# Evacuation of the transposed merged rows from PSUM by the scalar and vector engines, ahead of the output projection

A Trainium2 kernel in raw Bass, reviewed for correctness before it was run.

## The reference

~~~python
import jax, jax.numpy as jnp
from jax import lax
import numpy as np
D_MODEL = 2048
BATCH = 1
SEQ = 256
DEPTH = 1
N_HEADS = 16
HEAD_DIM = 128
ATTN_WIDTH = N_HEADS * HEAD_DIM
MOBA_BLOCK = 256
MOBA_TOPK = 3
Q_CHUNK = 64
CONV_WIDTH = 1024
CONV_KERNEL = 31
D_FF = 5632
LN_EPS = 1e-5
DN_ALPHA = (2 * DEPTH) ** 0.25
DN_BETA = (8 * DEPTH) ** -0.25
IN_SPLITS = [ATTN_WIDTH, ATTN_WIDTH, ATTN_WIDTH, 2 * CONV_WIDTH, D_MODEL, D_MODEL]
IN_COLS = sum(IN_SPLITS)
kernel_name = "moba_conformer_gated_hybrid_deepnorm"
def alibi_slopes():
    return jnp.asarray(np.array([2.0 ** (-8.0 * (h + 1) / N_HEADS) for h in range(N_HEADS)], dtype=np.float32))
def layer_norm(x, g, b):
    xf = x.astype(jnp.float32)
    mu = jnp.mean(xf, -1, keepdims=True)
    var = jnp.mean(jnp.square(xf - mu), -1, keepdims=True)
    return ((xf - mu) * lax.rsqrt(var + LN_EPS)).astype(x.dtype) * g + b
def swiglu(x, wg, wu, wd):
    return (jax.nn.silu(x @ wg) * (x @ wu)) @ wd
def moba_attention(q, k, v):
    B, H, S, Dh = q.shape
    L = MOBA_BLOCK
    nb = -(-S // L)
    pad = ((0, 0), (0, 0), (0, nb * L - S), (0, 0))
    kp = jnp.pad(k, pad)
    vp = jnp.pad(v, pad)
    k_blk = kp.reshape(B, H, nb, L, Dh)
    v_blk = vp.reshape(B, H, nb, L, Dh)
    k_mean = jnp.mean(k_blk.astype(jnp.float32), axis=3)
    q_blk = jnp.arange(S) // L
    gate = jnp.einsum('bhsd,bhnd->bhsn', q.astype(jnp.float32), k_mean)
    past = jnp.arange(nb)[None, :] < q_blk[:, None]
    gate = jnp.where(past, gate, -jnp.inf)
    n_sel = min(MOBA_TOPK, nb)
    _, sel_idx = lax.top_k(gate, n_sel)
    sel_valid = jnp.arange(n_sel)[None, :] < q_blk[:, None]
    scale = HEAD_DIM ** -0.5
    slopes = alibi_slopes()
    sl4 = slopes.reshape(1, H, 1, 1)
    sl5 = slopes.reshape(1, H, 1, 1, 1)
    bi = jnp.arange(B)[:, None, None, None]
    hi = jnp.arange(H)[None, :, None, None]
    def chunk(c):
        t0 = c * Q_CHUNK
        t = t0 + jnp.arange(Q_CHUNK)
        q_c = lax.dynamic_slice_in_dim(q, t0, Q_CHUNK, axis=2)
        idx_c = lax.dynamic_slice_in_dim(sel_idx, t0, Q_CHUNK, axis=2)
        val_c = lax.dynamic_slice_in_dim(sel_valid, t0, Q_CHUNK, axis=0)
        k_sel = k_blk[bi, hi, idx_c]
        v_sel = v_blk[bi, hi, idx_c]
        s_sel = idx_c[..., None] * L + jnp.arange(L)
        sc_sel = jnp.einsum('bhqd,bhqnld->bhqnl', q_c, k_sel).astype(jnp.float32) * scale
        sc_sel = sc_sel - sl5 * (t[:, None, None] - s_sel).astype(jnp.float32)
        sc_sel = jnp.where(val_c[:, :, None], sc_sel, -jnp.inf)
        own0 = (t0 // L) * L
        k_own = lax.dynamic_slice_in_dim(kp, own0, L, axis=2)
        v_own = lax.dynamic_slice_in_dim(vp, own0, L, axis=2)
        s_own = own0 + jnp.arange(L)
        sc_own = jnp.einsum('bhqd,bhld->bhql', q_c, k_own).astype(jnp.float32) * scale
        sc_own = sc_own - sl4 * (t[:, None] - s_own[None, :]).astype(jnp.float32)
        sc_own = jnp.where(s_own[None, :] <= t[:, None], sc_own, -jnp.inf)
        scores = jnp.concatenate([sc_sel.reshape(B, H, Q_CHUNK, n_sel * L), sc_own], axis=-1)
        p = jax.nn.softmax(scores, axis=-1)
        p_sel = p[..., :n_sel * L].reshape(B, H, Q_CHUNK, n_sel, L).astype(v.dtype)
        p_own = p[..., n_sel * L:].astype(v.dtype)
        return (jnp.einsum('bhqnl,bhqnld->bhqd', p_sel, v_sel)
                + jnp.einsum('bhql,bhld->bhqd', p_own, v_own))
    outs = lax.map(chunk, jnp.arange(S // Q_CHUNK))
    return outs.transpose(1, 2, 0, 3, 4).reshape(B, H, S, Dh)
def conformer_conv(u, w_dw, b_dw, ln_g, ln_b, w_pw2):
    a, g = jnp.split(u, 2, axis=-1)
    h = a * jax.nn.sigmoid(g)
    h = lax.conv_general_dilated(h, w_dw, window_strides=(1,), padding=[(CONV_KERNEL - 1, 0)],
                                 dimension_numbers=('NWC', 'WIO', 'NWC'),
                                 feature_group_count=CONV_WIDTH) + b_dw
    h = jax.nn.silu(layer_norm(h, ln_g, ln_b))
    return h @ w_pw2
def token_mixer(h, w_in, conv_dw, conv_db, conv_ln_g, conv_ln_b, w_conv_out, w_attn_out, w_out):
    B, S, _ = h.shape
    z = h @ w_in
    q, k, v, u, ga, gc = jnp.split(z, list(np.cumsum(IN_SPLITS)[:-1]), axis=-1)
    to_heads = lambda t: t.reshape(B, S, N_HEADS, HEAD_DIM).transpose(0, 2, 1, 3)
    o = moba_attention(to_heads(q), to_heads(k), to_heads(v))
    y_attn = o.transpose(0, 2, 1, 3).reshape(B, S, ATTN_WIDTH) @ w_attn_out
    y_conv = conformer_conv(u, conv_dw, conv_db, conv_ln_g, conv_ln_b, w_conv_out)
    merged = jax.nn.sigmoid(ga) * y_attn + jax.nn.sigmoid(gc) * y_conv
    return merged @ w_out
def setup_inputs(seed: int = 0) -> dict:
    key = jax.random.key(seed)
    ks = jax.random.split(key, 24)
    f32 = jnp.float32
    nrm = lambda k, shape, s: jax.random.normal(k, shape, f32) * s
    gain = lambda k, n: 1.0 + nrm(k, (DEPTH, n), 0.02)
    bias = lambda k, n: nrm(k, (DEPTH, n), 0.02)
    return {
        "x": jax.random.normal(ks[0], (BATCH, SEQ, D_MODEL), f32),
        "ln1_g": gain(ks[1], D_MODEL), "ln1_b": bias(ks[2], D_MODEL),
        "ffn1_wg": nrm(ks[3], (DEPTH, D_MODEL, D_FF), D_MODEL ** -0.5),
        "ffn1_wu": nrm(ks[4], (DEPTH, D_MODEL, D_FF), D_MODEL ** -0.5),
        "ffn1_wd": nrm(ks[5], (DEPTH, D_FF, D_MODEL), DN_BETA * D_FF ** -0.5),
        "w_in": nrm(ks[6], (DEPTH, D_MODEL, IN_COLS), D_MODEL ** -0.5),
        "conv_dw": nrm(ks[7], (DEPTH, CONV_KERNEL, 1, CONV_WIDTH), CONV_KERNEL ** -0.5),
        "conv_db": bias(ks[8], CONV_WIDTH),
        "conv_ln_g": gain(ks[9], CONV_WIDTH), "conv_ln_b": bias(ks[10], CONV_WIDTH),
        "w_conv_out": nrm(ks[11], (DEPTH, CONV_WIDTH, D_MODEL), DN_BETA * CONV_WIDTH ** -0.5),
        "w_attn_out": nrm(ks[12], (DEPTH, ATTN_WIDTH, D_MODEL), DN_BETA * ATTN_WIDTH ** -0.5),
        "w_out": nrm(ks[13], (DEPTH, D_MODEL, D_MODEL), DN_BETA * D_MODEL ** -0.5),
        "ln2_g": gain(ks[14], D_MODEL), "ln2_b": bias(ks[15], D_MODEL),
        "ffn2_wg": nrm(ks[16], (DEPTH, D_MODEL, D_FF), D_MODEL ** -0.5),
        "ffn2_wu": nrm(ks[17], (DEPTH, D_MODEL, D_FF), D_MODEL ** -0.5),
        "ffn2_wd": nrm(ks[18], (DEPTH, D_FF, D_MODEL), DN_BETA * D_FF ** -0.5),
        "ln3_g": gain(ks[19], D_MODEL), "ln3_b": bias(ks[20], D_MODEL),
    }
def reference(x, ln1_g, ln1_b, ffn1_wg, ffn1_wu, ffn1_wd, w_in, conv_dw, conv_db, conv_ln_g, conv_ln_b,
              w_conv_out, w_attn_out, w_out, ln2_g, ln2_b, ffn2_wg, ffn2_wu, ffn2_wd, ln3_g, ln3_b):
    h = x
    for l in range(DEPTH):
        h = layer_norm(DN_ALPHA * h + 0.5 * swiglu(h, ffn1_wg[l], ffn1_wu[l], ffn1_wd[l]), ln1_g[l], ln1_b[l])
        mix = token_mixer(h, w_in[l], conv_dw[l], conv_db[l], conv_ln_g[l], conv_ln_b[l],
                          w_conv_out[l], w_attn_out[l], w_out[l])
        h = layer_norm(DN_ALPHA * h + mix, ln2_g[l], ln2_b[l])
        h = layer_norm(DN_ALPHA * h + 0.5 * swiglu(h, ffn2_wg[l], ffn2_wu[l], ffn2_wd[l]), ln3_g[l], ln3_b[l])
    return h
_drawn_inputs = setup_inputs
def setup_inputs(seed=0):
    import zlib
    import numpy as np
    out = dict(_drawn_inputs(seed))
    spreads = {}
    factors = {'ln1_g': 2.681,
     'ln1_b': 2.69,
     'conv_db': 8.0,
     'conv_ln_g': 160.699,
     'conv_ln_b': 168.867,
     'ln2_g': 2.757,
     'ln2_b': 2.718,
     'ln3_g': 24.644,
     'ln3_b': 24.365}
    for name, (base, spread) in spreads.items():
        noise = np.random.default_rng([zlib.crc32(name.encode()), seed]).standard_normal(out[name].shape)
        drawn = base * np.exp(spread * noise) if base else spread * noise
        out[name] = __import__('jax').numpy.asarray(drawn.astype(out[name].dtype))
    for name, factor in factors.items():
        out[name] = (out[name] * factor).astype(out[name].dtype)
    return out
~~~

## The kernel before

This version failed with a data race:

~~~text
PsumBankConflict: PSUM bank conflict (core 0): DVE READ(tb) and the earlier Activation READ(tb) both use PSUM bank 4, partitions 0-31, and nothing orders them: the earlier instruction is Activation instruction #784 and engine DVE is only synchronized with Activation instructions through #783. Two engines may not access one 2048-byte PSUM bank within the same 32-partition quadrant at the same time, reads included and whether or not their bytes overlap (here partitions 0-127 on Activation and 0-127 on DVE): the bank is one single-ported RAM per partition and the hardware does not arbitrate. On trn2 the NEFF runs to completion and NRT reports TRAINIUM_NC_ERROR_TYPE_PSUM_COLLISION (NRT_EXEC_COMPLETED_WITH_ERR, code 1004), a colliding read can return corrupted data and a colliding Activation or DVE write is mostly dropped; measured for every pairing of a PE write, an Activation read or write and a DVE read or write in one block, clean across quadrants and across banks. Order the two with a semaphore wait, or put them on different banks. (neuron-cc's scheduler fences such pairs, in a pass concourse does not run; Tile serializes the accesses to each PSUM bank.)
Prior Instruction I-2903 : ACT Activation out=[dt.float32@raw_F_57_set:[[8192, 128], [1, 512]]] in=[dt.float32@tb_set:[[2048, 128], [1, 512]], 0, 1, 0] func=ActivationFunctionType.Copy  update:S[s_raw]++1
[cut]
~~~

Parts that the change does not touch are left out, as marked.

~~~python
from contextlib import ExitStack
import numpy as np
import concourse.bass as bass
from concourse import mybir
F32 = mybir.dt.float32
F32R = mybir.dt.float32r
ACT = mybir.ActivationFunctionType
ALU = mybir.AluOpType
AX_X = mybir.AxisListType.X
P = 128
D = 2048
T = 256
TT = T // P
FF = 5632
H = 16
DH = 128
CC = 1024
TAPS = 31
PAD = TAPS - 1
EPS = 1e-5
ALPHA = 2.0 ** 0.25
SCALE = DH ** -0.5
COLS = 512
UK = 2
UNIT = UK * COLS
RAW = 4
SPLIT = 8
SPLIT0 = 2
GROUP = 4
KD = D // P
UD = KD // UK
KF = FF // P
UF = KF // UK
KC = CC // P
UC = KC // UK
NFF = FF // COLS
ND = D // COLS
BLK = COLS // P
HG = 4
NG = H // HG
NORM_ORDER = ((0, 0), (0, 1), (1, 0), (1, 1), (0, 2), (0, 3), (1, 2), (1, 3))
SC = 3 * P
STEP = 32
QD = P // STEP
GK = 4
GW = GK * COLS
SLOTS = 6
MIX_SLOTS = 8
ALL_SLOTS = 11
RING = 4
PIECES = KD // GK
PLAIN = 8
A11, A21, A12, A22, S1, S2, S3, S4 = range(8)
BX, BY, BZ, BW = range(4)
PARTS = ((0, 0, 1), (0, 1, 2), (1, 0, 1), (1, 1, 2), (0, 2, 4), (1, 2, 4), (2, 0, 2), (2, 2, 4), (3, 0, 2), (3, 2, 4))
PARTED = 4
WARM = 10
FULL = ("P1a", "P1b", "D1", "D2", "P5a", "P5b", "P6a", "P3a", "P6b", "P3b", "P7a", "P7b", "D3", "P4a", "P2a", "P2b",
        "D4", "P4b")
FIRST = ("P1", "P5", "P2", "u1", "P6", "u3", "P7", "P3", "g1", "D3", "P4", "g3", "D4")
HALF_SOURCE = {"P1": "qa", "P5": "qa", "P6": "qa", "P4": "qa", "P7": "ra", "P3": "ua", "P2": "ga", "u1": "rb", "u3": "ub",
               "g1": "qb", "g3": "gb"}
FULL_LOADS = {"qa": "P4a", "qb": "P4b", "ra": "P7a", "D1": "D1", "ua": "P3a", "D2": "D2", "rb": "P7b", "ub": "P3b",
              "D3": "D3", "gb": "P2b", "ga": "P2a", "D4": "D4"}
FIRST_LOADS = {"qa": "P4", "ra": "P7", "ua": "P3", "ga": "u3", "rb": "u1", "ub": "u3", "qb": "g1", "D3": "D3", "gb": "g3",
               "D4": "D4"}
MIXING = ("P1a", "P1b", "Q1", "Q2", "P5a", "P5b", "P6a", "P3a", "P6b", "P3b", "P7a", "P7b", "Q3", "P4a", "P2a", "P2b",
          "P4b", "Q4")
MIXING_LOADS = {"qa": "P4a", "qb": "P4b", "ra": "P7a", "Q1": "Q1", "ua": "P3a", "Q2": "Q2", "rb": "P7b", "ub": "P3b",
                "Q3": "Q3", "ga": "P2a", "gb": "P2b", "Q4": "Q4"}
OUT_PAIR = ("P1a", "P1b", "P5a", "P5b", "P6a", "P3a", "P6b", "P3b", "P7a", "P7b", "P2a", "P2b", "P4a", "P4b")
OUT_LOADS = {"qa": "P4a", "qb": "P4b", "ra": "P7a", "rb": "P7b", "ua": "P3a", "ub": "P3b", "ga": "P2a", "gb": "P2b"}
WEIGHTS = {"qa": ("g", 0), "qb": ("g", 1), "ga": ("g", 2), "gb": ("g", 3), "ra": ("u", 0), "rb": ("u", 1), "ua": ("u", 2),
           "ub": ("u", 3)}
FULL_SUMS = ("T1a", "T3a", "T2a", "T2b", "T4b")
HALF_SUMS = (("T1", "T2", "T4"), ("T1", "T3", "T2", "T4"))
MIXING_SUMS = ("T1a", "T3a", "T2a", "T2b")
OUT_SUMS = ("T1a", "T1b", "T2a", "T2b")
OUT_PLAIN = (0, 3)
OUT_U, OUT_G = 1, 2
Q_COL, K_COL, V_COL, U_COL, GA_COL, GC_COL = 0, D, 2 * D, 3 * D, 3 * D + 2 * CC, 4 * D + 2 * CC
CONV_CHUNKS = (U_COL + CC, U_COL, U_COL + CC + COLS, U_COL + COLS)
BLOCK_CHUNKS = tuple((Q_COL + g * COLS, K_COL + g * COLS, V_COL + g * COLS) for g in range(NG)) + (
    (GA_COL + 2 * COLS, GA_COL, GA_COL + COLS), (GA_COL + 3 * COLS, GC_COL, GC_COL + COLS))
BLOCKS = len(BLOCK_CHUNKS)
GATE_CHUNKS = (GC_COL + 2 * COLS, GC_COL + 3 * COLS)
GATES = len(GATE_CHUNKS)
LAST_COLS = (slice(0, 2 * COLS), slice(2 * COLS, 3 * COLS), slice(3 * COLS, D))
HEADS_AT = (3, 4, 5, 6)
HEAD_TAPS = (0, 0, 0, 0, 2, 2, 3, 3, 3, 3)
BLOCK_TAPS = ((3, 3, 1, 1, 3, 1, 1, 1, 1, 1), *([HEAD_TAPS] * NG), (1, 1, 2, 2, 1, 2, 2, 2, 2, 2))
TAIL = ((9, 0), (9, 1), (10, 0), (10, 1), (10, 2), (10, 3))
TAIL_SEEDS = ((0, 0), (0, 1), (1, 0), (1, 1), (2, 0), (3, 0), (2, 1), (3, 1))
# ... lines 94 to 275 left out
def build(nc, stream, groups, xT, x, ln, conv_ln, conv_w, conv_b, consts, out):
    attn_out, conv_out = segments()
    UNITS = conv_out.unit(0, ND * UC)
    G = Groups()
# ... lines 280 to 282 left out
    bounce = nc.dram_tensor("bounce", (TT, QD, STEP, QD, BLK, STEP), F32, kind="Internal").ap()
    k_bounce = nc.dram_tensor("k_bounce", (QD, STEP, QD, TT, BLK, STEP), F32, kind="Internal").ap()
    q_bounce = nc.dram_tensor("q_bounce", (QD, STEP, QD, TT, BLK, STEP), F32, kind="Internal").ap()
    kept = nc.dram_tensor("kept", (P, TT, D), F32, kind="Internal").ap()
    heads_out = nc.dram_tensor("heads_out", (NG, P, HG, T), F32, kind="Internal").ap()
    ctx = ExitStack()
    with ctx:
# ... lines 290 to 348 left out
        oT_lo = place("oT_lo", [P, H, T], F32R, at=h_at)
        oT_hi = place("oT_hi", [P, H, T], F32R, at=more_at)
        at = [c_at - 4 * GW]
        def mix(name, shape, dt=F32):
# ... lines 353 to 382 left out
        acc = ctx.enter_context(nc.psum_tensor("acc", [P, 4, COLS], F32))
        tb = ctx.enter_context(nc.psum_tensor("tb", [P, 4, COLS], F32))
        def sem(name):
            return ctx.enter_context(nc.semaphore(name))
# ... lines 387 to 391 left out
        acc_out = [sem("acc_out0"), sem("acc_out1")]
        tr_full = sem("tr_full")
        lhs_hi = sem("lhs_hi")
        lhs_lo = sem("lhs_lo")
# ... lines 396 to 483 left out
        TH = HG + HG + 2
        t_convo = t_heads + TH * NG
        t_convt = t_convo + 4
        t_merge = t_convt + 4
        t_ln2 = t_merge + 2 * ND
        def lo_count(n):
            return n + 1 - PARTED
# ... lines 491 to 529 left out
        def out_piece(p, t):
            blocks, rows = slice(GK * p, GK * (p + 1)), slice(t * P, (t + 1) * P)
            return oT_hi[:, blocks, rows], oT_lo[:, blocks, rows]
        def merged_bank(c, t):
            return 2 * t + c % 2
        def source(f, b, name):
# ... lines 536 to 555 left out
        def _(sp):
# ... lines 557 to 644 left out
            load_group(KO)
            sp.wait_ge(tr_full, t_convt + 4)
            load_group(KO + 1)
            load_group(KO + 2)
# ... lines 649 to 670 left out
        def _(act):
# ... lines 672 to 680 left out
            def tile_full(seg, i, c, last, t):
                if t == 0:
                    act.wait_ge(tile0_full, seg.chunk(i, c) + 1)
                else:
                    act.wait_ge(unit_used, seg.unit(i, last) + 1)
            def block_hi(dst, bank, filled):
                act.wait_ge(tr_full, filled)
                act.activation(dst, tb[:, bank].rearrange("p (b n) -> p b n", b=BLK), ACT.Copy).then_inc(lhs_hi, 1)
            def after_norm(t0, b0, ahead):
                def piece_hi(n):
                    t, p = NORM_ORDER[n]
                    block_hi(piece(p, t)[0], 2 * t + p % 2, t0 + n + 1)
                def keep_raw(n):
                    t, p = NORM_ORDER[n]
# ... lines 695 to 781 left out
            def first_block(f):
                b = 1
                X, Y, Z, W = (tb[:, bank] for bank in (BX, BY, BZ, BW))
# ... lines 785 to 810 left out
            def full_block(f, b):
                X, Y, Z, W = (bank_sets[b % 2][:, bank] for bank in (BX, BY, BZ, BW))
# ... lines 813 to 897 left out
                act.wait_ge(part_loaded[h], 16)
                act.activation(g_hi[:, k, first:last], g_raw[slot_of[k]][:, first:last], ACT.Copy).then_inc(part_hi, 1)
            def quarter_hi(p):
                act.wait_ge(x_loaded[3], 16)
                for t in range(TT):
                    act.activation(piece(p, t)[0], x_stage[:, GK * p:GK * (p + 1), t * P:(t + 1) * P],
                                   ACT.Copy).then_inc(x_hi, 1)
            for q, blocks in enumerate((slice(0, 2), slice(2, 4), slice(4, 8))):
                act.wait_ge(x_loaded[q], 16)
                act.activation(xF_hi[:, A11:A21 + 1, blocks], x_stage[:, blocks].rearrange("p k (t n) -> p t k n", t=TT),
                               ACT.Copy).then_inc(x_hi, 1)
                for h in ((0, 1, 2, 3), (4, 5), (6, 7))[q]:
                    part_split(h)
            quarter_hi(2)
            part_split(8)
            part_split(9)
            split_plain(4, 4)
            quarter_hi(3)
            split_plain(5, 5)
            factors_hi(0)
            split_plain(6, 6)
            split_plain(7, 7)
            ffn(0)
            def split_conv(g):
                split_plain(G.first["conv"] + g, G.load_at["conv", g])
            def split_gate(g):
                split_plain(G.first["gates"] + g, G.load_at["gates", g])
            def conv_block(n):
                for t in range(TT):
                    act.wait_ge(tr_full, t_conv + 2 * n + t + 1)
                    act.activation(ch[:, BLK * n:BLK * (n + 1), PAD + t * P:PAD + (t + 1) * P],
                                   tb[:, t].rearrange("p (b n) -> p b n", b=BLK), ACT.Copy).then_inc(ch_ready, 1)
            def conv_gate(n):
                act.wait_ge(g_used, conv_used(2 * n))
                for t in range(TT):
                    act.activation(act_sb[:, t], acc[:, t], ACT.Sigmoid).then_inc(acc_out[0], 1)
            def keys_out(g, t):
                act.wait_ge(g_used, mix_used(g, ("P2b", "P4b")[t]))
                act.activation(k_sb[:, t], acc[:, (BY, BX)[t]], ACT.Copy if g < NG else ACT.Sigmoid).then_inc(k_out, 1)
            def queries_out(g):
                act.wait_ge(g_used, mix_used(g, "Q4"))
                if g < NG:
                    act.wait_ge(v_out, 2 * g + 2)
                for t in range(TT):
                    if g < NG:
                        act.activation(act_sb[:, t], tb[:, 2 + t], ACT.Copy).then_inc(q_out, 1)
                    else:
                        act.activation(gate_q[:, t], tb[:, 2 + t], ACT.Sigmoid).then_inc(q_out, 1)
            def queries_turned(g):
                act.wait_ge(q_loaded, 16 * QD * (g + 1))
                if g:
                    act.wait_ge(o_stored, 16 * g)
                for t in range(TT):
                    act.activation(qT[:, :, t * P:(t + 1) * P].rearrange("p b (a n) -> p a b n", a=QD), q_sq[:, :, t],
                                   ACT.Copy).then_inc(qT_ready, 1)
            def exponents(g, pair):
                act.wait_ge(smax_ready, 3 * g + 3)
                for h in (2 * pair, 2 * pair + 1):
                    for q, cols in enumerate((slice(0, P), slice(P, SC))):
                        n = HG * q + h
                        act.activation(pr[:, h, cols], pr[:, h, cols], ACT.Exp, bias=nmax[:, n:n + 1], scale=SCALE,
                                       accum_out=ssum[:, n:n + 1]).then_inc(exp_ready, 1)
            def weights_turned(g, pair):
                for h in (2 * pair, 2 * pair + 1):
                    act.wait_ge(tr_full, turned(g) + HG + h + 1)
                    act.activation(pT[:, h], tb[:, h % 2, 0:SC], ACT.Copy).then_inc(pT_ready, 1)
            def heads_done(g, pair):
                act.wait_ge(tr_full, turned(g) + 2 * HG + pair + 1)
                act.activation(o_sb[:, 2 * pair:2 * pair + 2], tb[:, pair].rearrange("p (h n) -> p h n", h=2),
                               ACT.Copy).then_inc(o_ready, 1)
            def save_value(g, t, behind):
                fork("mix", g, act_sb[:, t], acc[:, BX], behind)
            def mixing_block(g):
                f = "mix"
                heads = 0 < g <= NG
                split_loaded(f, g, "P1a", "qa")
                if g:
                    keys_out(g - 1, 0)
                split_loaded(f, g, "P1b", "qb")
                if g:
                    keys_out(g - 1, 1)
                split_loaded(f, g, "Q1", "Q1")
                if g:
                    queries_out(g - 1)
                split_loaded(f, g, "Q2", "Q2")
                split_sum(f, g, "P5a", "qa", "T1a")
                if g == 0:
                    conv_block(1)
                fork(f, g, acc[:, BY], acc[:, BX], "P1b")
                if heads:
                    split_sum(f, g, "P5b", "qb", "T1b")
                else:
                    act.wait_ge(t1b_ready, first_sums(f, g))
                    split(f, g, "P5b", "qb")
                split_sum(f, g, "P6a", "qa", "T2a")
                if heads:
                    queries_turned(g - 1)
                split_loaded(f, g, "P3a", "ua")
                split_sum(f, g, "P6b", "qb", "T2b")
                if g:
                    act.wait_ge(v_out, 2 * g)
                else:
                    act.wait_ge(acc_out[1], 4)
                fork(f, g, acc[:, BZ], acc[:, BW], "P5b")
                if g > NG:
                    for t in range(TT):
                        act.activation(vt[:, t], vt[:, t], ACT.Sigmoid)
                split_loaded(f, g, "P3b", "ub")
                if g:
                    act.wait_ge(t3a_ready, 16 * g)
                    split(f, g, "P7a", "ra")
                else:
                    split_sum(f, g, "P7a", "ra", "T3a")
                if heads:
                    exponents(g - 1, 0)
                act.wait_ge(t3b_ready, fulls(f, g))
                split(f, g, "P7b", "rb")
                save_value(g, 0, "P6b")
                split_loaded(f, g, "Q3", "Q3")
                if heads:
                    exponents(g - 1, 1)
                act.wait_ge(t4a_ready, fulls(f, g))
                split(f, g, "P4a", "qa")
                split_loaded(f, g, "P2a", "ga")
                save_value(g, 1, "P7b")
                split_loaded(f, g, "P2b", "gb")
                if heads:
                    weights_turned(g - 1, 0)
                act.wait_ge(t4b_ready, 16 * (g + 1))
                split(f, g, "P4b", "qb")
                if heads:
                    weights_turned(g - 1, 1)
                split_loaded(f, g, "Q4", "Q4")
                if heads:
                    heads_done(g - 1, 0)
                    heads_done(g - 1, 1)
            def gate_out(c):
                act.wait_ge(g_used, gate_used(c))
                for t in range(TT):
                    act.activation(gate_rows_of(c)[:, t], acc[:, 2 * gate_pair(c) + t],
                                   ACT.Sigmoid).then_inc(acc_out[gate_pair(c)], 1)
            def pair_out(dst, bank, used, ready):
                act.wait_ge(g_used, used)
                act.activation(dst, bank, ACT.Sigmoid).then_inc(ready, 1)
            def heads_hi(g):
                act.wait_ge(o_loaded, 16 * NG)
                four = slice(HG * g, HG * (g + 1))
                act.activation(oT_hi[:, four], oT[:, four], ACT.Copy).then_inc(lhs_hi, 1)
            def conv_ahead(n):
                for g in ((0, 1), (), (2,), (3,), (4,))[n]:
                    split_conv(g)
            after_norm(t_ln1, b_ln1, conv_ahead)
            split_conv(5)
            split_conv(6)
            factors_hi("mix")
            split_conv(7)
            conv_gate(0)
            for g in range(8, 15):
                split_conv(g)
            conv_block(0)
            split_conv(15)
            conv_gate(1)
            act.wait_ge(kept_out, 16 * TT * ND)
            for g in range(BLOCKS):
                mixing_block(g)
            split_gate(0)
            pair_out(sig_c[:, 0, 0], acc[:, BY], mix_used(BLOCKS - 1, "P2b"), k_out)
            split_gate(1)
            pair_out(sig_c[:, 0, 1], acc[:, BX], mix_used(BLOCKS - 1, "P4b"), k_out)
            split_gate(2)
            for t in range(TT):
                pair_out(sig_a[:, ND - 1, t], tb[:, 2 + t], mix_used(BLOCKS - 1, "Q4"), q_out)
            split_gate(3)
            act.wait_ge(v_out, 2 * BLOCKS)
            for t in range(TT):
                act.activation(sig_c[:, 1, t], sig_c[:, 1, t], ACT.Sigmoid)
            heads_hi(0)
            for g in range(PIECES, PIECES * GATES):
                if g % PIECES == PIECES - 1:
                    gate_out(g // PIECES - 1)
                split_gate(g)
                if g in HEADS_AT:
                    heads_hi(HEADS_AT.index(g))
            hi(attn_out, 0, 0, 1, 2, 3)
            gate_out(GATES - 1)
            hi(attn_out, 0, 4, 5, 6, 7)
            hi(attn_out, 1, *range(UD))
            hi(attn_out, 2, *range(UD))
            hi(attn_out, 3, 0, 1, 2, 3)
            for t in range(TT):
                act.wait_ge(ln_ready, 8 + t + 1)
                act.activation(ct[:, t], ct[:, t], ACT.Silu).then_inc(silu_ready, 1)
            hi(attn_out, 3, 4, 5)
            for t in range(TT):
                for half in range(2):
                    block_hi(cT_hi[:, BLK * half:BLK * (half + 1), t * P:(t + 1) * P], 2 * t + half,
                             t_convt + 2 * t + half + 1)
            hi(attn_out, 3, 6, 7)
            def merged_hi(c):
                for t in range(TT):
                    block_hi(oT_hi[:, BLK * c:BLK * (c + 1), t * P:(t + 1) * P], merged_bank(c, t),
                             t_merge + 2 * c + t + 1)
                    if c < 2:
                        act.activation(raw_F[:, (A11, A21)[t], BLK * c:BLK * (c + 1)],
                                       tb[:, merged_bank(c, t)].rearrange("p (b n) -> p b n", b=BLK),
                                       ACT.Copy).then_inc(s_raw, 1)
            def split_out(m, p):
                split_plain(G.first["out", m] + p, G.load_at["plain out", m, p])
            def save_out(t, behind):
                fork("out", 0, act_sb[:, t], acc[:, BX], behind)
            def out_pair():
                f, g = "out", 0
                split_loaded(f, g, "P1a", "qa")
                split_loaded(f, g, "P1b", "qb")
                factors_hi(f)
                split_sum(f, g, "P5a", "qa", "T1a")
                fork(f, g, acc[:, BY], acc[:, BX], "P1b")
                split_sum(f, g, "P5b", "qb", "T1b")
                split_sum(f, g, "P6a", "qa", "T2a")
                split_loaded(f, g, "P3a", "ua")
                act.wait_ge(acc_out[1], 2 * (u1_end + 1))
                fork(f, g, acc[:, BZ], acc[:, BW], "P5b")
                split_sum(f, g, "P6b", "qb", "T2b")
                split_loaded(f, g, "P3b", "ub")
                act.wait_ge(t3a_ready, 16 * BLOCKS)
                split(f, g, "P7a", "ra")
                act.wait_ge(t3b_ready, fulls(f, g))
                split(f, g, "P7b", "rb")
                save_out(0, "P6b")
                split_loaded(f, g, "P2a", "ga")
                split_loaded(f, g, "P2b", "gb")
                save_out(1, "P7b")
                act.wait_ge(t4a_ready, fulls(f, g))
                split(f, g, "P4a", "qa")
                act.wait_ge(t4b_ready, 16 * (BLOCKS + 1))
                split(f, g, "P4b", "qb")
            hi(conv_out, 0, *range(12))
            merged_hi(0)
            hi(conv_out, 0, 12, 13, 14, 15)
            merged_hi(1)
            split_out(0, 0)
            split_out(0, 1)
            merged_hi(2)
            split_out(0, 2)
            merged_hi(3)
            split_out(0, 3)
            out_pair()
            for p in range(PIECES):
                split_out(1, p)
            n2, k2 = G.first[1, 0], G.load_at[1, 0, 0]
            def up_ahead(n):
                for g in ((0, 1), (2,), (), (3,), (4,))[n]:
                    loaded(k2 + g)
                    g_split(n2 + g, g_raw[slot_of[k2 + g]])
            after_norm(t_ln2, b_ln2, up_ahead)
            ffn(1)
        @block.vector
        def _(dve):
            steps = [0]
            pieces_done = [0]
            def lo(seg, i, *units):
                for j in units:
                    dve.wait_ge(hi_ready, seg.unit(i, j) + 1)
                    s = seg.split(j)
                    dve.tensor_tensor(w_lo[:, s], raw[:, seg.raw(j)], f32(w_hi[:, s]),
                                      ALU.subtract).then_inc(lo_ready, 1)
            def tile_full(seg, i, c, last, t):
                if t == 0:
                    dve.wait_ge(tile0_full, seg.chunk(i, c) + 1)
                else:
                    dve.wait_ge(unit_used, seg.unit(i, last) + 1)
            def block_lo(dst, hi_part, bank, done):
                dve.wait_ge(lhs_hi, done)
                dve.tensor_tensor(dst, tb[:, bank].rearrange("p (b n) -> p b n", b=BLK), f32(hi_part),
                                  ALU.subtract).then_inc(lhs_lo, 1)
            def step(ins):
                ins.then_inc(ln_step, 1)
                steps[0] += 1
                return steps[0]
            def g_lo_of(n, source):
                dve.wait_ge(g_hi_ready, lo_count(n))
                dve.tensor_tensor(g_lo[:, n % RING], source[:], f32(g_hi[:, n % RING]),
                                  ALU.subtract).then_inc(g_lo_ready, 1)
            def loaded(k):
                dve.wait_ge(g_loaded[slot_of[k]], 16 * (slot_count[k] - sum(slot_of[h] == slot_of[k] for h in range(PARTED))))
            def add(out, a, b):
                dve.tensor_tensor(out[:], a[:], b[:], ALU.add).then_inc(t_ready, 1)
            def lo_group(f, b, name, load):
                g_lo_of(G.at[f, b, name], source(f, b, load))
            def split_done(f, b, name):
                dve.wait_ge(g_lo_ready, lo_count(G.at[f, b, name]))
            def load_done(f, b, name):
                loaded(G.load_at[f, b, name])
            def gate_rows(f, b, between=None):
                for t in range(TT):
                    dve.wait_ge(gated_ffn, TT * ups(f, b) + t + 1)
                    if b == 0:
                        up_in = acc[:, BW if t else BZ]
                        dve.wait_ge(g_used, G.first[f, 0] + PLAIN)
                        dve.scalar_tensor_tensor(out=act_sb[:, t], in0=act_sb[:, t], scalar=0.5, in1=up_in,
                                                 op0=ALU.mult, op1=ALU.mult).then_inc(multiplied, 1)
                    else:
                        dve.wait_ge(upped, TT * ((NFF - 1) * f + b))
                        dve.scalar_tensor_tensor(out=act_sb[:, t], in0=act_sb[:, t], scalar=0.5, in1=c_sb[:, t],
                                                 op0=ALU.mult, op1=ALU.mult).then_inc(multiplied, 1)
                if between:
                    between()
                for t in range(TT):
                    dve.wait_ge(multiplied, TT * ups(f, b) + TT)
                    dve.transpose(h_sq[:, t].rearrange("p c b n -> p b c n"),
                                  act_sb[:, t].rearrange("p (b c n) -> p b c n", b=BLK, c=QD)).then_inc(squared, 1)
            def up_rows(f, b, t):
                bank, n = ((BZ, 2), (BW, 3))[t]
                behind = ("P3b", "P5b")[t] if is_full(b) else ("P3", "u3")[t]
                dve.wait_ge(forked, forks(f, b, n))
                dve.wait_ge(g_used, G.at[f, b, behind] + 1)
                dve.tensor_tensor(c_sb[:, t], bank_sets[b % 2][:, bank], c_sb[:, t], ALU.subtract).then_inc(upped, 1)
            def hidden_lo(f, b):
                for t in range(TT):
                    dve.wait_ge(h_hi, TT * ups(f, b) + t + 1)
                    dve.tensor_tensor(by_step(hT_lo, b, t), h_in[:, t], f32(by_step(hT_hi, b, t)),
                                      ALU.subtract).then_inc(h_lo, 1)
            def half_sums_before(f, b):
                qa, ra, ua = (source(f, b, name) for name in ("qa", "ra", "ua"))
                load_done(f, b, "ra")
                split_done(f, b, "P1")
                add(qa, qa, ra)
                if f:
                    load_done(f, b, "ua")
                    dve.wait_ge(t_ready, G.sum_no[f, b, "T1"])
                    add(ra, ra, ua)
                else:
                    factor_lo(f, 2)
                    factor_lo(f, 3)
                    load_done(f, b, "ua")
            def second_half_sum(f, b):
                qa = source(f, b, "qa")
                split_done(f, b, "P5")
                add(qa, qa, source(f, b, "ua"))
            def fourth_half_sum(f, b):
                qa = source(f, b, "qa")
                split_done(f, b, "P6")
                load_done(f, b, "ga")
                add(qa, qa, source(f, b, "ga"))
            def first_block(f):
                b = 1
                lo_group(f, b, "P1", "qa")
                half_sums_before(f, b)
                lo_group(f, b, "P5", "qa")
                second_half_sum(f, b)
                lo_group(f, b, "P2", "ga")
                gate_rows(f, 0, lambda: lo_group(f, b, "u1", "rb"))
                lo_group(f, b, "P6", "qa")
                fourth_half_sum(f, b)
                lo_group(f, b, "u3", "ub")
                lo_group(f, b, "P7", "ra")
                lo_group(f, b, "P3", "ua")
                lo_group(f, b, "g1", "qb")
                lo_group(f, b, "D3", "D3")
                hidden_lo(f, 0)
                lo_group(f, b, "P4", "qa")
                up_rows(f, b, 0)
                lo_group(f, b, "g3", "gb")
                up_rows(f, b, 1)
                lo_group(f, b, "D4", "D4")
            def full_block(f, b):
                qa, qb, ra, ua, ub, gb = (source(f, b, name) for name in ("qa", "qb", "ra", "ua", "ub", "gb"))
                lo_group(f, b, "P1a", "qa")
                lo_group(f, b, "P1b", "qb")
                split_done(f, b, "P1a")
                load_done(f, b, "ra")
                add(qa, qa, ra)
                lo_group(f, b, "D1", "D1")
                gate_rows(f, b - 1)
                lo_group(f, b, "D2", "D2")
                load_done(f, b, "ua")
                dve.wait_ge(t_ready, G.sum_no[f, b, "T1a"])
                add(ra, ra, ua)
                lo_group(f, b, "P5a", "qa")
                split_done(f, b, "P5a")
                add(qa, qa, ua)
                lo_group(f, b, "P5b", "qb")
                lo_group(f, b, "P6a", "qa")
                load_done(f, b, "ub")
                split_done(f, b, "P5b")
                add(qb, qb, ub)
                lo_group(f, b, "P3a", "ua")
                lo_group(f, b, "P6b", "qb")
                lo_group(f, b, "P3b", "ub")
                lo_group(f, b, "P7a", "ra")
                hidden_lo(f, b - 1)
                lo_group(f, b, "P7b", "rb")
                lo_group(f, b, "D3", "D3")
                load_done(f, b, "gb")
                split_done(f, b, "P6b")
                add(qb, qb, gb)
                lo_group(f, b, "P4a", "qa")
                lo_group(f, b, "P2a", "ga")
                up_rows(f, b, 0)
                lo_group(f, b, "P2b", "gb")
                lo_group(f, b, "D4", "D4")
                up_rows(f, b, 1)
                lo_group(f, b, "P4b", "qb")
            def gate_last(f, t):
                b = NFF - 1
                dve.wait_ge(gated_ffn, TT * ups(f, b) + t + 1)
                dve.wait_ge(upped, TT * ((NFF - 1) * f + b - 1) + t + 1)
# ... lines 1305 to 1553 left out
            def biased_scores(g, pair):
                for h in (2 * pair, 2 * pair + 1):
                    dve.wait_ge(tr_full, turned(g) + h + 1)
                    dve.scalar_tensor_tensor(out=pr[:, h], in0=alibi[:, 0:SC],
                                             scalar=alibi[:, SC + HG * g + h:SC + HG * g + h + 1],
# ... lines 1559 to 1574 left out
            def values(g):
                if 0 < g <= NG:
                    dve.wait_ge(tr_full, turned(g))
                for t in range(TT):
                    bank, n, behind = ((BZ, 2, "P3b"), (BW, 3, "P5b"))[t]
# ... lines 1580 to 1689 left out
            for g in range(PIECES * GATES):
                lo_gate(g)
                taps(6 if g - 1 in HEADS_AT else 8)
                if g - 1 in HEADS_AT:
                    n = HEADS_AT.index(g - 1)
                    four = slice(HG * n, HG * (n + 1))
                    dve.wait_ge(lhs_hi, b_heads + n + 1)
                    dve.tensor_tensor(oT_lo[:, four], oT[:, four], f32(oT_hi[:, four]),
                                      ALU.subtract).then_inc(lhs_lo, 1)
            def attn_rows(i, tiles=range(TT)):
# ... lines 1700 to 1703 left out
            def conv_stats(t, half):
                dve.wait_ge(tr_full, t_convo + TT * half + t + 1)
                return dve.bn_stats(stats[:, t, half], tb[:, 2 * t + half])
            for j in range(UD):
# ... lines 1708 to 1761 left out
            def merged_lo(c):
                for t in range(TT):
                    blocks, rows = slice(BLK * c, BLK * (c + 1)), slice(t * P, (t + 1) * P)
                    block_lo(oT_lo[:, blocks, rows], oT_hi[:, blocks, rows], merged_bank(c, t),
                              b_merge + 2 * c + t + 1)
            lo(conv_out, 0, 0, 1, 2, 3)
# ... lines 1768 to 1971 left out
        def _(pe):
# ... lines 1973 to 2002 left out
            def turn(bank, blocks):
                for n, b in enumerate(blocks):
                    mm = pe.transpose(tb[:, bank, n * P:(n + 1) * P], b, ident[:])
                mm.then_inc(tr_full, 1)
            def turn_act(bank, t):
                turn(bank, [act_sb[:, t, n * P:(n + 1) * P] for n in range(BLK)])
            oT_parts = (oT_hi, oT_lo)
            cT_parts = (cT_hi, cT_lo)
            def wait_lhs(n):
# ... lines 2012 to 2120 left out
            def first_block(f):
                b = 1
                X, Y, Z, W = (tb[:, bank] for bank in (BX, BY, BZ, BW))
# ... lines 2124 to 2139 left out
            def full_block(f, b):
                X, Y, Z, W = (bank_sets[b % 2][:, bank] for bank in (BX, BY, BZ, BW))
# ... lines 2142 to 2237 left out
            def scores(g, pair):
# ... lines 2239 to 2247 left out
                for h in (2 * pair, 2 * pair + 1):
                    pe.matmul(tb[:, h % 2, 0:P], qT[:, h, 0:P], kT[:, :, 0, h], start=True, stop=True)
                    pe.matmul(tb[:, h % 2, P:2 * P], qT[:, h, P:T], kT[:, :, 0, h], start=True, stop=True)
                    pe.matmul(tb[:, h % 2, 2 * P:SC], qT[:, h, P:T], kT[:, :, 1, h], start=True,
                              stop=True).then_inc(tr_full, 1)
            def turn_p(g, pair):
                pe.wait_ge(p_ready, (2 * HG + 1) * g + 1 + 4 * (pair + 1))
# ... lines 2255 to 2257 left out
            def outputs(g, pair):
                pe.wait_ge(pT_ready, HG * g + 3 + pair)
                pe.wait_ge(v_out, 2 * g + 2)
                for h in (2 * pair, 2 * pair + 1):
# ... lines 2262 to 2264 left out
                    mm = pe.matmul(o[:, P:T], vt[:, 1, cols], pT[:, h, T:SC], start=False, stop=True)
                mm.then_inc(tr_full, 1)
            def query_group(g, p):
                plain_piece(G.at["mix", g, f"Q{p + 1}"], (tb[:, 2], tb[:, 3]), p)
            def mixing_block(g):
                f = "mix"
                heads = 0 < g <= NG
                X, Y, Z, W = (acc[:, bank] for bank in (BX, BY, BZ, BW))
# ... lines 2273 to 2353 left out
            def turn_merged(c):
                for t in range(TT):
                    pe.wait_ge(merged, 2 * c + t + 1)
                    if c >= 2:
                        pe.wait_ge(lhs_lo, b_merge + 2 * (c - 2) + t + 1)
                        pe.wait_ge(s_raw, 4 + 2 * (c - 2) + t + 1)
                    turn(merged_bank(c, t), [sig_a[:, c, t, n * P:(n + 1) * P] for n in range(BLK)])
            for c in range(ND):
                chunk(conv_out, 0, c * UC, UC, 0, cT_parts, u0_convo + c, ready={(0, 0): wait_lhs(b_merge)} if c == 0 else {},
# ... lines 2363 to 2378 left out
            def out_pair():
                f, g = "out", 0
                X, Y, Z, W = (acc[:, bank] for bank in (BX, BY, BZ, BW))
# ... lines 2382 to 2451 left out
def kernel(**inputs):
# ... lines 2453 to 2468 left out
    args = [nc.dram_tensor(f"in_{n}", a.shape, mybir.dt.from_np(a.dtype), kind="ExternalInput").ap()
            for n, a in arrays.items()]
    out = nc.dram_tensor("out_0", (T, D), F32, kind="ExternalOutput").ap()
# ... lines 2472 to 2475 left out
~~~

## The change

The merged attention and convolution rows are transposed into `tb`. The scalar engine takes a rounded high part from each bank and, for the first two column groups, also a raw copy in `raw_F` for the factor sums of the paired output product. The vector engine then subtracts the high part from the same bank to get the low part. The change takes the raw copy first and the high part second, so that the `lhs_hi` increment that releases the vector engine comes after the scalar engine's last read of the bank.

~~~diff
--- before.py
+++ after.py
@@ -1094,14 +1094,15 @@
                              t_convt + 2 * t + half + 1)
             hi(attn_out, 3, 6, 7)
             def merged_hi(c):
                 for t in range(TT):
-                    block_hi(oT_hi[:, BLK * c:BLK * (c + 1), t * P:(t + 1) * P], merged_bank(c, t),
-                             t_merge + 2 * c + t + 1)
                     if c < 2:
+                        act.wait_ge(tr_full, t_merge + 2 * c + t + 1)
                         act.activation(raw_F[:, (A11, A21)[t], BLK * c:BLK * (c + 1)],
                                        tb[:, merged_bank(c, t)].rearrange("p (b n) -> p b n", b=BLK),
                                        ACT.Copy).then_inc(s_raw, 1)
+                    block_hi(oT_hi[:, BLK * c:BLK * (c + 1), t * P:(t + 1) * P], merged_bank(c, t),
+                             t_merge + 2 * c + t + 1)
             def split_out(m, p):
                 split_plain(G.first["out", m] + p, G.load_at["plain out", m, p])
             def save_out(t, behind):
                 fork("out", 0, act_sb[:, t], acc[:, BX], behind)
~~~

## The check

The check is the build for the chip, then a run in the instruction-level simulator with its race detector on. The run must end, and the outputs must be finite and agree with the reference within bounds. The ways it can end:

A. it passes
B. a data race: two accesses to the same memory (SBUF, PSUM or DRAM) that nothing orders, a PSUM bank conflict among them
C. a semaphore race: a wait that different increments can meet, or an increment or clear that is not ordered with a wait and can change what the wait sees
D. deadlock or hang: instructions wait on each other for ever, whether the build finds the cycle, the simulator stops, or the run times out
E. NaN or inf turns up in an output or on the way
F. wrong values: finite, but they differ from the reference by more than the check allows
G. a read of memory that was never written or still holds another tile's data, or an access out of bounds
H. the build refuses the kernel: no space, an operand or instruction that the hardware rules do not allow, or a check of the builder such as low-precision accumulation
I. the chip stops the program with an error

## The review, before the run

**The reported conflict.** In the old order `block_hi` raised `lhs_hi`, and the raw copy then read the same bank. `block_lo` needs only `dve.wait_ge(lhs_hi, done)`, so its read of `tb` could overlap the raw copy. The Trainium skill's page "PSUM — Partial Sum Buffer" counts two reads from different engines on one bank and quadrant as a collision. The message fits: Activation #783 is the high part and #784 is the raw copy.

**The new order, c = 0 and t = 0, bank 0.**
- ACT waits for `tr_full` at `t_merge + 1`, copies to `raw_F` (`s_raw` +1), then runs `block_hi` (`lhs_hi` +1).
- ScalarE is an in-order queue, and the detector's "synchronized ... through #783" treats it as a prefix. `lhs_hi` at `b_merge + 1` therefore covers both ACT reads, and DVE's read follows them.
- The second `tr_full` wait, inside `block_hi`, has the same value and is already met.

**All banks.** `merged_bank` is `2 * t + c % 2`.
- The visits are c=0: 0, 2; c=1: 1, 3; c=2: 0, 2; c=3: 1, 3.
- While DVE subtracts from bank 0, ACT goes to bank 2, which is another bank.
- For c = 2 and 3 there is no raw copy, so `block_hi` is ACT's last read of the bank within `merged_hi`.

**Rewriting by PE.**
- `turn_merged` for c >= 2 waits for `lhs_lo` at `b_merge + 2 * (c - 2) + t + 1` and for `s_raw` at `4 + 2 * (c - 2) + t + 1`.
- For c=2, t=0 these are `b_merge + 1` and 5: the low part and the raw copy of c=0, t=0, both from bank 0.
- For c=3, t=1 they are `b_merge + 4` and 8, belonging to c=1, t=1 in bank 3.
- The base of 4 requires exactly four raw copies from the first `after_norm`. `NORM_ORDER` holds four pieces with p < 2, which fits, but the body of `keep_raw` is not shown.

**Counts.**
- The change adds and removes no increment. `lhs_hi` still gains 8 and `s_raw` gains 4 over the four calls.
- `t_ln2 = t_merge + 2 * ND` matches 8 transposes.
- In the visible code `lhs_hi` and `s_raw` are raised by ACT alone, in a fixed order. No wait can be met by different increments there.

**Deadlock.** The raw copy waits only for the `tr_full` value that `block_hi` already needed. ACT gains no dependence on DVE, so no new cycle appears.

**`raw_F` reuse.**
- The copy runs one ACT instruction earlier, with the same waits before it. Its ordering against older readers of `raw_F` is unchanged.
- Its slices are `(A11, A21)[t]`, blocks 0 to 3 and 4 to 7. They are distinct, and 512 columns match one bank.

**Numerics and build.** The same values go to the same places with the same function. Source and destination shapes are those of the old code. ACT reads PSUM and writes SBUF, which is legal.

**`after_norm`.** It also has a high part and a raw copy per bank. The first call runs long before the merge. The message most likely names the merge, because a rough count of ACT compute instructions puts #784 there. That pattern has then already run clean once, and the second call uses the same code.

**Least trust: everything after the merge.** The old run stopped around the first merged block, so that run did not exercise `out_pair`, the second norm or `ffn(1)`.
- The visible numbers agree. `t3a_ready` at `16 * BLOCKS` follows block 5's 80 with 96. `t4b_ready` at `16 * (BLOCKS + 1)` follows 96 with 112.
- `OUT_SUMS` lists T1a, T1b, T2a and T2b, and ACT's `split_sum` calls ask for the same four.
- ACT's split order P1a, P1b, P5a, P5b, P6a, P3a, P6b, P3b, P7a, P7b, P2a, P2b, P4a, P4b equals `OUT_PAIR`.
- `save_out(0, "P6b")` and `save_out(1, "P7b")` come after their groups are split.
- The vector and tensor sides of that phase are omitted. A second bank conflict, for instance between factor sums read from `tb` and a later user of those banks, cannot be excluded.

Chances: A 0.62, B 0.16, C 0.03, D 0.07, E 0.02, F 0.06, G 0.02, H 0.01, I 0.01.

Forecast: A

## The result

The version passed the check. It also gave the right result on a Trainium2 chip.

## Why

The two versions differ only in `merged_hi`. The earlier one stopped with a bank conflict and this one passed in the simulator and on the chip. That pair of runs ties the fault to the order of the two ACT reads there.

**The site.** The message names a copy from `tb` to `raw_F` that updates `s_raw`. Its bank 4 is `tb` bank 0 if `acc`, allocated just before with four banks, holds banks 0 to 3. `merged_bank(c, t)` returns `2 * t + c % 2`. Among the trips with `c < 2` only c=0, t=0 gives 0, because the others give 2, 1 and 3. `after_norm` is unchanged by the diff and this version passed, so the conflict did not lie there.

**Order between ACT and DVE.** DVE's read in `block_lo` waits only on `dve.wait_ge(lhs_hi, done)`. Before the change the increment came from the high part and the raw copy came after it, outside what the wait covered. The message says the same: the reader was synchronized through #783 and the earlier access was #784. Now the raw copy is issued first and `block_hi` raises `lhs_hi` last. One wait therefore covers both reads, since ACT runs its queue in order.

**Order between PE and the raw copy.** The moved copy brings its own `act.wait_ge(tr_full, t_merge + 2 * c + t + 1)`. Formerly the wait inside `block_hi` stood in front of it. Moving the copy without adding the wait would have let ACT read the bank before the transpose of that trip was complete. That slip was not run. The second wait, inside `block_hi`, has the same value and costs no order.

**Order when PE rewrites a bank.** For `c >= 2`, `turn_merged` waits for `lhs_lo` at `b_merge + 2 * (c - 2) + t + 1` and `s_raw` at `4 + 2 * (c - 2) + t + 1`. For c=2, t=0 these are `b_merge + 1` and 5, which are the low part and raw copy of c=0, t=0, if the first norm leaves `s_raw` at 4. In the new order the `lhs_lo` wait already implies the raw copy: the copy precedes `lhs_hi`, which precedes DVE's subtraction. The `s_raw` wait is now redundant for this bank's safety, but harmless.

**Counts and cycles.** No increment was added or removed: over four calls `lhs_hi` still gains 8 and `s_raw` gains 4. The added wait asks for a value ACT already needed at that point, so it creates no new dependence and no cycle.

**Values.** The same copies go to the same slices with the same function. Only their order within a trip changed.

**What is not settled.** The pass shows that the paired output product, the second norm and the last feed-forward run clean, but the printed lines do not by themselves prove every ordering there. The base of 4 on `s_raw` rests on four raw copies in the first norm, which fits `NORM_ORDER` but is not counted out in printed code.

## On a chip

The Trainium skill's page "PSUM — Partial Sum Buffer" says that the chip does not arbitrate two engines on one bank and quadrant, and that the collision depends on their accesses meeting in time. A chip run that happens to miss the overlap would therefore not prove order, so here the race detector's pass carries the ordering and the chip run confirms that this program gave the right result.

## The review in hindsight

The forecast was right. The deciding step was that "`lhs_hi` at `b_merge + 1` therefore covers both ACT reads, and DVE's read follows them", joined with the check that no increment changed and that the new wait asks for nothing new.

One argument was not shown, though its conclusion was right. To place the conflict in the merge and not in `after_norm`, the review said "a rough count of ACT compute instructions puts #784 there", and then concluded that the other pattern "has then already run clean once". The count is not given and cannot be checked from that line. The bank number narrows the merge trips to c=0, t=0, but it does not separate the merge from the first norm, whose first piece in `NORM_ORDER` also uses bank 0. The present pass, with `after_norm` unchanged, is what separates them.

The review also did not note that the `s_raw` wait in `turn_merged` became implied by the `lhs_lo` wait.

## What to carry to other kernels

When one engine reads a PSUM bank twice and a semaphore then hands the bank to another engine, the other engine's waits must cover the last of the reads; here that was done by putting the increment on the last read. Two reads by different engines that overlap in time on one bank and quadrant raise the collision error just as a read and a write do, as the PSUM skill page states. When an instruction is moved ahead of another, check which wait used to stand in front of it and give it that wait explicitly. Then recount every semaphore and confirm that the added wait asks for a value the engine already needed at that point.
